# A change to a kernel

A Trainium2 kernel in Tile. Each change is traced through the code before it is run; then its result is given, and at the end why.

## The inputs

From the reference program:

~~~python
D_MODEL = 2048
BATCH = 1
SEQ = 256
DEPTH = 1
D_CONV = D_MODEL // 2
CONV_GROUPS = 16
CONV_WIDTH = 3
D_ATTN = D_MODEL - D_CONV
N_HEADS = 8
HEAD_DIM = D_ATTN // N_HEADS
D_MIX = D_CONV + D_ATTN
D_IN = 4 * D_CONV + 4 * D_ATTN
MOBA_BLOCK = 256
MOBA_TOPK = 3
Q_CHUNK = 64
EPS = 1e-6
CONV_WIDTH_2 = D_MODEL // 2
CONV_KERNEL = 31
SSM_WIDTH = D_MODEL // 2
SSM_GROUP = 16
SSM_GROUPS = SSM_WIDTH // SSM_GROUP
SSM_STATE = 64
N_BRANCHES = 2
IN_WIDTH = 2 * CONV_WIDTH_2 + SSM_WIDTH + N_BRANCHES * D_MODEL
PEER_HEADS = 8
PEER_KEYS = 128
PEER_EXPERTS = PEER_KEYS * PEER_KEYS
PEER_QDIM = 256
PEER_HALF = PEER_QDIM // 2
PEER_TOPK = 16
PEER_TOKEN_BLOCK = 128
RMS_EPS = 1e-6
LN_EPS = 1e-5
DT_MIN = 1e-3
DT_MAX = 1e-1
_drawn_inputs = setup_inputs
def setup_inputs(seed=0):
    out = dict(first_inputs(seed))
    for name, value in second_inputs(seed + 1).items():
        if name != "x":
            out[name + "_2"] = value
    return out
def setup_inputs(seed=0):
    import zlib
    import numpy as np
    out = dict(_drawn_inputs(seed))
    spreads = {}
    factors = {'norm_mix_2': 3.772,
     'b_gate_2': 26.162,
     'conv_b_dw_2': 13.373,
     'conv_ln_g_2': 13.105,
     'conv_ln_b_2': 24.348,
     'ssm_a_re_2': 64.0,
     'ssm_a_im_2': 19.653,
     'ssm_log_dt_2': 20.602,
     'ssm_b_re_2': 31.662,
     'ssm_b_im_2': 31.44,
     'ssm_c_re_2': 32.6,
     'ssm_c_im_2': 30.749,
     'norm_final_2': 20.167,
     'norm_ffn_2': 13.841}
    for name, (base, spread) in spreads.items():
        noise = np.random.default_rng([zlib.crc32(name.encode()), seed]).standard_normal(out[name].shape)
        drawn = base * np.exp(spread * noise) if base else spread * noise
        out[name] = __import__('jax').numpy.asarray(drawn.astype(out[name].dtype))
    for name, factor in factors.items():
        out[name] = (out[name] * factor).astype(out[name].dtype)
    return out
~~~

## The kernel

This version passes the check below. Parts that the changes do not touch are left out, as marked.

~~~python
from contextlib import ExitStack
import numpy as np
import concourse.bass as bass
import concourse.tile as tile
from concourse import mybir
from concourse._compat import with_exitstack
from concourse.masks import make_identity
F32 = mybir.dt.float32
F32R = mybir.dt.float32r
U32 = mybir.dt.uint32
I32 = mybir.dt.int32
AF = mybir.ActivationFunctionType
ALU = mybir.AluOpType
AX = mybir.AxisListType
P = 128
T = 256
D = 2048
KT = 16
NH = 8
EPS = 1e-6
LN_EPS = 1e-5
NEG = -1e30
GROUPS = [(0, 32), (32, 32), (64, 32)]
NS_ = 96
NT = T - NS_
TPS = 2048 // NT
def FV(ap):
    return ap.bitcast(F32)
PCOLS = [
# ... lines 30 to 33 left out
NPAR = sum(n for _, n in PCOLS)
class Weave:
    def __init__(self):
        self.gens = []
        self.free = []
        self.fine = []
        self.paced = []
        self.pace, self.paced_credit = 0.76 * 2350, 0
        self.credit = 0
        self.fine_credit = 0
    def add(self, gen, free=False):
        (self.free if free else self.gens).append(gen)
# ... lines 46 to 65 left out
    def run_paced(self):
        for gen in list(self.paced):
            self.paced_credit = min(self.paced_credit + self.pace, self.pace)
            while self.paced_credit > 0:
                try:
                    cost = next(gen)
                except StopIteration:
                    self.paced.remove(gen)
                    break
                if cost is None:
                    break
                self.paced_credit -= cost
    def run_fine(self, budget):
        self.fine_credit = min(self.fine_credit + budget, budget)
        for gen in list(self.fine):
            while self.fine_credit > 0:
                try:
                    self.fine_credit -= next(gen)
                except StopIteration:
                    self.fine.remove(gen)
                    break
    def drain(self):
        while self.gens or self.free or self.fine:
            self.credit = 0
            self.run_fine(1e9)
            self.run(1e9)
        self.credit = 0
    def finish(self, gen):
        for _ in gen:
            pass
        for q in (self.gens, self.free, self.fine, self.paced):
            if gen in q:
                q.remove(gen)
@with_exitstack
def body(ctx, tc, xT, par, wst, kst, bblk, cblk, gfin, uexp, vexp, out):
    nc = tc.nc
    big = ctx.enter_context(tc.tile_pool(name="big", bufs=1))
    psp = ctx.enter_context(tc.tile_pool(name="psp", bufs=1, space=bass.MemoryType.PSUM))
    drp = ctx.enter_context(tc.tile_pool(name="drp", bufs=1, space=bass.MemoryType.DRAM))
    ctx.enter_context(tc.manual_schedule())
    S = {}
    def slots(ks, dt=F32):
        for k in ks:
            S[k] = big.tile([P, 1024 if k in (24, 25) else 2048], dt, tag=f"s{k}", name=f"s{k}")
        return [S[k] for k in ks]
    B = [psp.tile([P, 512], F32, name=f"b{i}") for i in range(8)]
    prm = big.tile([P, NPAR], F32, name="prm")
    ident = big.tile([P, P], F32, name="ident")
    onesm = big.tile([P, P], F32, name="onesm")
    mask = big.tile([P, P], F32, name="mask")
    small = big.tile([P, 128], F32, name="small")
    col, o = {}, 0
    for nm, n in PCOLS:
        col[nm] = prm[:, o:o + n]
        o += n
    RAW, HI, LO = slots(range(0, 3)), slots(range(3, 6), F32R), slots(range(6, 8), F32R)
    slots([24, 25])
    LDH, LDL = 2, 1
    WU = 192
# ... lines 125 to 130 left out
    EARLY = []
    w_free, w_slot = [], {}
    def raw_of(i):
        return RAW[i % 3] if i < WU else EARLY[i - WU] if i < WU + 3 else S[w_slot[i]]
    def raw_free(i):
        if i < WU:
            return i - 3 < ws["lo"]
        if i < WU + 3:
            return bool(EARLY)
        if i < WU + 6:
            return i - 6 < ws["lo"]
        return bool(w_free)
    def w_release(i):
        k = w_slot.pop(i, None)
        if k is not None:
            w_free.append(k)
    def w_load():
        i = ws["dma"]
        if i >= WU + 3:
            w_slot[i] = i - WU - 3 if i < WU + 6 else w_free.pop(0)
        src, dst_view = order[i]
        nc.sync.dma_start(dst_view(raw_of(i)), src)
        ws["dma"] += 1
    def w_hi():
        i = ws["hi"]
        if i not in whole:
            nc.scalar.activation(hi_of(i), raw_of(i), AF.Copy)
        ws["hi"] += 1
    def w_lo():
        i = ws["lo"]
        if i not in whole:
            nc.vector.tensor_tensor(out=lo_of(i), in0=raw_of(i), in1=FV(hi_of(i)), op=ALU.subtract)
        ws["lo"] += 1
    def w_loads():
        while ws["dma"] < len(order) and raw_free(ws["dma"]):
            w_load()
    def w_ahead(i):
        last = len(order) - 1
        w_loads()
        while ws["lo"] <= min(i + LDL, last) and ws["dma"] > ws["lo"]:
            if ws["hi"] <= ws["lo"]:
                w_hi()
            w_lo()
            w_loads()
        while ws["hi"] <= min(i + LDH, last) and ws["dma"] > ws["hi"]:
            w_hi()
# ... lines 177 to 186 left out
    TMPS = S[24]
    NRING = 4
    free_units = [S[25][:, k * T:(k + 1) * T] for k in range(4)]
    free_pairs = []
    def tmp():
        k = tcur["n"]
        tcur["n"] = (k + 1) % NRING
        return TMPS[:, k * T:(k + 1) * T]
    def hold(n=1):
        return (free_units if n == 1 else free_pairs).pop(0)
    def drop(ap, n=1):
        (free_units if n == 1 else free_pairs).append(ap)
    def step(mm, evac, budget=2600.0, fine=0.0):
        i = ws["n"]
        while pend:
            pend.pop(0)()
        w_ahead(i)
        parts = mm(raw_of(i)) if i in whole else mm(hi_of(i), lo_of(i))
        for _ in parts or ():
            weave.run_fine(fine)
        ws["n"] += 1
        if i in whole:
            w_release(i)
        pend.append(evac)
        weave.run(budget)
        weave.run_paced()
    def flush():
        while pend:
            pend.pop(0)()
    def mm_k(ps, wh, wl, xs, ks, start, stop, woff=0):
        n = len(ks)
        for j, k in enumerate(ks):
            a, b = wh[:, woff + j * P:woff + (j + 1) * P], wl[:, woff + j * P:woff + (j + 1) * P]
            xh, xl = xs(k)
            nc.tensor.matmul(ps, a, xh, start=(start and j == 0), stop=False)
            nc.tensor.matmul(ps, a, xl, start=False, stop=False)
            nc.tensor.matmul(ps, b, xh, start=False, stop=(stop and j == n - 1))
    def mm_perm(ps, wh, wl, xs, perm):
        for j, k in enumerate(perm):
            a, b = wh[:, k * P:(k + 1) * P], wl[:, k * P:(k + 1) * P]
            xh, xl = xs(k)
            nc.tensor.matmul(ps, a, xh, start=(j == 0), stop=False)
            nc.tensor.matmul(ps, a, xl, start=False, stop=False)
            nc.tensor.matmul(ps, b, xh, start=False, stop=(j == len(perm) - 1))
            if j % 4 == 3:
                yield
    def mm_wide(ps, wh, wl, xs2, perm):
        if ps.shape[-1] == T:
            yield from mm_perm(ps, wh, wl, lambda k: (xs2(k)[:, :T], xs2(k)[:, T:]), perm)
            return
        for j, k in enumerate(perm):
            a, b = wh[:, k * P:(k + 1) * P], wl[:, k * P:(k + 1) * P]
            x2 = xs2(k)
            nc.tensor.matmul(ps, a, x2, start=(j == 0), stop=False)
            nc.tensor.matmul(ps[:, :T], b, x2[:, :T], start=False, stop=(j == len(perm) - 1))
            if j % 4 == 3:
                yield
    def total(ps, dst=None):
        if ps.shape[-1] == T:
            return ps
        t = tmp()
        nc.scalar.activation(t, ps[:, T:], AF.Copy)
        dst = t if dst is None else dst
        nc.vector.tensor_tensor(out=dst, in0=ps[:, :T], in1=t, op=ALU.add)
        return dst
    def copy_to(ps, dst):
        if ps.shape[-1] == T:
            nc.scalar.activation(dst, ps, AF.Copy)
        else:
            total(ps, dst)
        return dst
    def hl2(slots):
        def f(k):
            return slots[k // 4][:, (k % 4) * 512:(k % 4 + 1) * 512]
        return f
    def hl_view(slots):
        def f(k):
            s = slots[k // 4]
            o = (k % 4) * 512
            return s[:, o:o + T], s[:, o + T:o + 512]
        return f
    def t_view(slots):
        def f(k):
            return slots[k // 8][:, (k % 8) * T:(k % 8 + 1) * T]
        return f
    def split_to(src, xh, xl):
        nc.scalar.activation(xh, src, AF.Copy)
        nc.vector.tensor_tensor(out=xl, in0=src, in1=FV(xh), op=ALU.subtract)
# ... lines 275 to 278 left out
        nc.vector.tensor_scalar(m, ps, scale, eps, op0=ALU.mult, op1=ALU.add)
# ... lines 280 to 291 left out
    rbuf = big.tile([P, T], F32, name="rbuf")
    NS = [B[6][:, 0:64], B[7][:, 0:64]]
    sqsum = big.tile([P, T], F32, name="sqsum")
    def sum_tokens(sq, start, stop):
        for tt in range(2):
            nc.tensor.matmul(NS[tt], sq[:, tt * P:(tt + 1) * P], onesm[:, 0:64], start=start, stop=stop)
    def need_sqrt():
        nc.scalar.activation(small[:, 127:128], eps_t, AF.Sqrt)
    def norm_rb(fill=None):
        c = small[:, 96:106]
        m, s, r, u = c[:, 0:2], c[:, 2:4], c[:, 4:6], c[:, 6:8]
        V = nc.vector
# ... lines 304 to 319 left out
    def norm_hl(xv, gain, hv, scratch, fill=None):
        V = nc.vector
# ... lines 322 to 361 left out
    xv = t_view(x_s)
# ... lines 363 to 375 left out
    NB = B[7]
# ... lines 377 to 390 left out
    MB = [0]
    banks = [0, 1, 2]
    def mmbank():
        MB[0] = (MB[0] + 1) % len(banks)
        return B[banks[MB[0]]][:, :T]
    def mmbank2(wide=True):
        MB[0] = (MB[0] + 1) % len(banks)
        b = B[banks[MB[0]]]
        return b if wide else b[:, :T]
    AUX = [0]
    def aux():
        AUX[0] = (AUX[0] + 1) % 2
        return B[3 + AUX[0]]
# ... lines 404 to 406 left out
        def f():
            q = copy_to(ps, sl(q_s, j))
            sq = hold()
            nc.scalar.activation(sq, q, AF.Square)
            def g():
                yield None
                for tt in range(2):
                    nc.tensor.matmul(B[5 + tt][:, j * 64:(j + 1) * 64], sq[:, tt * P:(tt + 1) * P], onesm[:, 0:64],
                                     start=True, stop=True)
                drop(sq)
            weave.add(g(), True)
        return f
    def ev_k(ps, j):
        def f():
            k = copy_to(ps, sl(k_s, j))
            sq = hold()
            nc.scalar.activation(sq, k, AF.Square)
            def g():
                yield None
                pk = aux()[:, :T]
                nc.tensor.matmul(pk, onesm, sq, start=True, stop=True)
                drop(sq)
                yield None
                s = tmp()
                nc.scalar.activation(s, pk, AF.Sqrt, scale=1.0 / P, bias=eps_t)
                r = tmp()
                nc.vector.reciprocal(r, s)
                nc.vector.scalar_tensor_tensor(
                    out=sl(k_s, j), in0=sl(k_s, j), scalar=kvec, in1=r, op0=ALU.mult, op1=ALU.mult)
                yield 2200
            weave.add(g(), True)
        return f
    def ev_v(ps, j):
        def f():
            vt = hold()
            copy_to(ps, vt)
            def g():
                yield None
                pv = NB[:, (j % 2) * T:(j % 2 + 1) * T]
                for tt in range(2):
                    nc.tensor.transpose(pv[:, tt * P:(tt + 1) * P], vt[:, tt * P:(tt + 1) * P], ident)
                drop(vt)
                yield None
                nc.scalar.activation(sl(v_s, j), pv, AF.Copy)
            weave.add(g(), True)
        return f
    ATN = B[6]
    def q_scale():
        yield None
        yield None
        t0 = small[:, 24:40]
        for tt in range(2):
            nc.scalar.activation(t0[:, tt * 8:tt * 8 + 8], B[5 + tt].rearrange("p (h c) -> p h c", h=8)[:, :, 0],
                                 AF.Sqrt, scale=1.0 / P, bias=eps_t)
        nc.vector.reciprocal(rq, t0)
        nc.vector.tensor_scalar(rq, rq, P ** -0.5, None, op0=ALU.mult)
# ... lines 463 to 511 left out
    def ev_copy(ps, dst):
        def f():
            copy_to(ps, dst)
        return f
    def ev_c(ps, j):
        def f():
            u = sl(u_s, j)
            nc.vector.tensor_tensor(out=u, in0=total(ps), in1=u, op=ALU.mult)
            def g():
                w = [col["convw"][:, j * 3 + k:j * 3 + k + 1] for k in range(3)]
                t = tmp()
                nc.vector.tensor_scalar(t, u, w[2], None, op0=ALU.mult)
                nc.vector.scalar_tensor_tensor(
                    out=t[:, 1:], in0=u[:, :T - 1], scalar=w[1], in1=t[:, 1:], op0=ALU.mult, op1=ALU.add)
                nc.vector.scalar_tensor_tensor(
                    out=t[:, 2:], in0=u[:, :T - 2], scalar=w[0], in1=t[:, 2:], op0=ALU.mult, op1=ALU.add)
                nc.scalar.activation(u, t, AF.Copy)
                yield 1300
            weave.add(g(), True)
        return f
    SQB = B[6][:, T:512]
    def ev_b(ps, j):
        def f():
            u = sl(u_s, j)
            nc.vector.tensor_tensor(out=u, in0=total(ps), in1=u, op=ALU.mult)
            sq = hold()
            nc.scalar.activation(sq, u, AF.Square)
            def g():
                yield None
                nc.tensor.matmul(SQB, onesm, sq, start=(j == 0), stop=(j == 7))
                drop(sq)
                if j == 7:
                    yield None
                    yield from rstd(SQB, 1.0 / 1024, EPS, rconv)
            weave.add(g(), True)
        return f
    rconv = big.tile([P, T], F32, name="rconv")
    def ev_z(ps, src, gain, r, j, k):
        def f():
            z = tmp()
            nc.scalar.activation(z, total(ps, z), AF.Silu)
            u = sl(src, j)
            nc.vector.scalar_tensor_tensor(
                out=u, in0=u, scalar=gain[:, j:j + 1], in1=r, op0=ALU.mult, op1=ALU.mult)
            nc.vector.tensor_tensor(out=u, in0=u, in1=z, op=ALU.mult)
            split_to(u, *yv(k))
        return f
    decay = big.tile([P, 32], F32, name="decay")
    pi2 = small[:, 63:64]
    cpr3 = [S[23][:, k * 1024:(k + 1) * 1024].rearrange("p (s c) -> p s c", s=32) for k in range(2)]
    tabd = drp.tile([32, P, 2, T], F32, name="tabd")
    nc.gpsimd.memset(pi2, float(np.pi / 2))
    def ssm_params():
        sp = S[15]
        cnt = [0]
        V = nc.vector
        def new(n=32):
            o = cnt[0]
            cnt[0] += n
            return sp[:, o:o + n]
        def ts(out, a, s1, op0, s2=None, op1=None):
            if op1 is None:
                V.tensor_scalar(out, a, s1, None, op0=op0)
            else:
                V.tensor_scalar(out, a, s1, s2, op0=op0, op1=op1)
        def tt(out, a, b, op):
            V.tensor_tensor(out=out, in0=a, in1=b, op=op)
        MAGIC = 12582912.0
        A, M_, SU = ALU.add, ALU.mult, ALU.subtract
# ... lines 581 to 639 left out
        G = nc.gpsimd.tensor_tensor
# ... lines 641 to 697 left out
        ps = mmbank2(1)
# ... lines 699 to 716 left out
    def residual_step(ps, j, xsv, ysv, perm, then=lambda j: None, last=lambda f: f()):
# ... lines 718 to 729 left out
                def f():
                    sum_tokens(sqsum, True, False)
                    sum_tokens(sq, False, True)
                    drop(sq)
# ... lines 734 to 740 left out
        ps = mmbank2(1 and j < KT - 1)
# ... lines 742 to 744 left out
    xd = drp.tile([2, P, 2048], F32, name="xd")
# ... lines 746 to 750 left out
    def bload(ct):
        nc.scalar.dma_start(bexp[ct % 2], bblk[ct])
# ... lines 753 to 761 left out
    WB, YB, LB = B[2:6], B[6], B[7]
    ncre = S[25].rearrange("p (s c) -> p s c", s=32)
    def tload(s):
        nc.scalar.dma_start(tabs[s % 4].rearrange("p (c t) -> p c t", c=2), tabd[s])
    def ssm():
# ... lines 767 to 772 left out
        M_, A, SU = ALU.mult, ALU.add, ALU.subtract
        for it in range(19):
# ... lines 775 to 795 left out
            if it >= 4 and it % 2 == 0:
                ct = (it - 4) // 2
                nc.vector.scalar_tensor_tensor(
                    out=sl(uA, ct), in0=sl(uA, ct), scalar=col["ssmd"][:, ct:ct + 1],
                    in1=YB[:, :T], op0=M_, op1=A)
            if 2 <= it < 16:
                tload(2 * it)
                tload(2 * it + 1)
            if 1 <= it < 17:
# ... lines 805 to 831 left out
                yield 3100
            else:
                yield None
        free_units.extend(units)
    def conv():
        for cp in range(4):
            while conv_ready[0] <= 2 * cp + 1:
                yield None
            cts = (2 * cp, 2 * cp + 1)
            w = lambda ct, k: col["cwdw"][:, ct * 31 + k:ct * 31 + k + 1]
            for ct in cts:
                nc.scalar.activation(sl(acc, ct), sl(glu, ct), AF.Identity, scale=w(ct, 30),
                                     bias=col["cbdw"][:, ct:ct + 1])
            for k in range(29, -1, -1):
                sh = 30 - k
# ... lines 847 to 860 left out
        for ct in range(9):
            if ct < 8:
                a = sl(acc, ct)
                nc.vector.tensor_tensor(out=a, in0=a, in1=mu, op=ALU.subtract)
                while not free_units:
                    yield None
                sq = hold()
# ... lines 868 to 877 left out
        yield from rstd(LB[:, T:], 1.0 / 1024, LN_EPS, rconv)
        cvs.extend(slots([20, 23], F32R))
        cv = hl_view(cvs)
        for ct in range(8):
# ... lines 882 to 885 left out
        for ct in range(8):
            a = sl(acc, ct)
            nc.scalar.activation(a, a, AF.Silu, scale=col["lng"][:, ct:ct + 1], bias=col["lnb"][:, ct:ct + 1])
        yield 0
        yield None
        for ct in range(8):
            nc.scalar.activation(cv(ct)[0], sl(acc, ct), AF.Copy)
            if ct in (3, 7):
                yield 0
# ... lines 895 to 900 left out
    def z_split():
        while ssm_gen in weave.gens:
            yield None
        z_s.extend(slots([19, 22], F32R))
        zv = hl_view(z_s)
        for ct in range(8):
# ... lines 907 to 909 left out
        for ct in range(8):
            nc.scalar.activation(zv(ct)[0], sl(uA, ct), AF.Copy)
            if ct == 3:
                yield 0
# ... lines 914 to 925 left out
    def ev_u(ps, j):
        def f():
            nc.scalar.activation(sl(uA, j), ps, AF.Copy)
            ssm_ready[0] += 1
        return f
    def ev_glu(ps, j):
        def f():
            s = tmp()
            nc.scalar.activation(s, ps, AF.Sigmoid)
            nc.vector.tensor_tensor(out=sl(glu, j), in0=sl(glu, j), in1=s, op=ALU.mult)
            conv_ready[0] += 1
        return f
    def ev_gate(ps, dst, j):
        def f():
            nc.scalar.activation(dst, ps, AF.Sigmoid, bias=col["bgate"][:, j:j + 1])
        return f
    allk = range(KT)
    mix = lambda: 4200.0 if ssm_gen in weave.gens else 3100.0
    proj = lambda ps: lambda wh, wl: mm_perm(ps, wh, wl, hv, allk)
    ps, ps2 = mmbank(), mmbank()
    first_tiles([ps, ps2], hv, [ev_u(ps, 0), ev_u(ps2, 1)])
    for j in range(2, 8):
        ps = mmbank()
        step(proj(ps), ev_u(ps, j), mix())
    for j in range(8):
        ps = mmbank()
        step(proj(ps), ev_copy(ps, sl(glu, j)), mix())
        ps = mmbank()
        step(proj(ps), ev_glu(ps, j), mix())
    for j in range(32):
        ps = mmbank()
        if j == 24:
            weave.finish(ssm_gen)
        step(proj(ps), ev_gate(ps, (g0 if j < 16 else g1)(j % 16), j), mix())
    weave.finish(z_gen)
    flush()
    mv, zv = hl_view(h_s), hl_view(z_s)
    x_s = slots([8, 9])
    xv = t_view(x_s)
    for c in range(2):
        nc.gpsimd.dma_start(x_s[c], xd[c])
    banks[:] = [0, 1, 2, 3]
    def ev_vg(pss, j):
        def f():
            s = tmp()
            nc.scalar.activation(s, pss[1], AF.Sigmoid)
            nc.vector.tensor_tensor(out=s, in0=pss[0], in1=s, op=ALU.mult)
            nc.vector.tensor_tensor(out=g1(j), in0=s, in1=g1(j), op=ALU.mult)
        return f
    def ev_co(pss, j):
        def f():
            for k in range(2):
                e = 2 * j + k
                nc.vector.tensor_tensor(out=g0(e), in0=pss[k], in1=g0(e), op=ALU.mult)
                nc.vector.tensor_tensor(out=g0(e), in0=g0(e), in1=g1(e), op=ALU.add)
                split_to(g0(e), *mv(e))
        return f
    def two(pss, xs):
        def f(wh, wl):
            for k in range(2):
                mm_k(pss[k], wh, wl, xs, range(8), True, True, woff=k * 1024)
        return f
# ... lines 988 to 996 left out
    def split_x(j):
        if not p_s:
            p_s.extend(slots(range(14, 18), F32R))
        xh, xl = hl_view(p_s)(j)
        g = col["gffn"][:, j:j + 1]
        nc.scalar.activation(xh, xv(j), AF.Copy, scale=g)
        nc.vector.scalar_tensor_tensor(out=xl, in0=xv(j), scalar=g, in1=FV(xh), op0=ALU.mult, op1=ALU.subtract)
    weave.drain()
    for j in range(KT):
        ps = mmbank2(1 and j < KT - 1)
        residual_step(ps, j, xv, hl2(h_s), allk, split_x, last_sum.append)
    banks[:] = [0, 1, 2]
    pv = hl_view(p_s)
    allk = range(KT)
    qbuf = []
    rb_s = sqsum
    def ev_pq(ps, j):
        def f():
            q_ready[j] = qbuf[j % 4]
            nc.vector.tensor_tensor(out=q_ready[j], in0=ps, in1=rb_s, op=ALU.mult)
        return f
    q_ready = {}
    ps = mmbank()
    step(lambda wh, wl: mm_perm(ps, wh, wl, pv, allk), ev_pq(ps, 0), 0)
    last_sum.pop(0)()
    slots([11, 12, 13, 18, 19, 20, 21, 22, 23])
    qbuf.extend(S[12][:, k * T:(k + 1) * T] for k in range(4))
    rb = norm_rb()
    nc.scalar.activation(rb_s, rb, AF.Copy)
    xd2 = drp.tile([2, P, 2048], F32, name="xd2")
    xrow = drp.tile([NS_, D], F32, name="xrow")
    hrow = drp.tile([NS_, D], F32, name="hrow")
    ysum = drp.tile([64, D], F32, name="ysum")
    NSP = 6
    STAY = [16, 16, 16, 16]
    assert 16 * NSP + sum(STAY) == NT
    gd = drp.tile([16, P, NSP, 8, 16], F32, name="gd")
    for c in range(2):
        nc.gpsimd.dma_start(xd2[c], x_s[c])
    def transpose(pb, view, dst, q):
        for d in range(4):
            nc.tensor.transpose(pb[:, d * P:(d + 1) * P], view(4 * q + d)[:, 0:P], ident)
        return lambda: nc.scalar.activation(dst[:, q * 512:(q + 1) * 512], pb, AF.Copy)
    n_s = [S[20], S[21]]
    nv = t_view(n_s)
    scor = [S[22], S[23]]
    keys, scr = S[13], S[11]
    nc.sync.dma_start(keys, kst)
    free_pairs.clear()
    ring = [14, 15, 16, 17, 8]
    def act_at(i):
        s = S[ring[i // TPS % len(ring)]]
        return s[:, i % TPS * NT:(i % TPS + 1) * NT]
    iota = big.tile([P, P], F32, name="iota")
    ones_i = scr[:, 0:P].bitcast(I32)
    nc.gpsimd.iota(ones_i, pattern=[[1, P]], base=0, channel_multiplier=0)
    nc.gpsimd.tensor_copy(iota, ones_i)
    def normed():
        for k in range(KT):
            nc.vector.scalar_tensor_tensor(
                out=nv(k), in0=xv(k), scalar=col["gffn"][:, k:k + 1], in1=rb_s, op0=ALU.mult, op1=ALU.mult)
            if k % 4 == 3:
                transpose(B[6 + k // 4 % 2], xv, S[19], k // 4)()
                yield 1900
        EARLY.extend(slots([8, 9, 10]))
        nc.gpsimd.dma_start(xrow, S[19][0:NS_, :])
        w_loads()
        weave.add(tr_gen, True)
    def transposes():
        for q in range(4):
            f = transpose(B[6 + q % 2], nv, S[18], q)
            yield None
            f()
        nc.gpsimd.dma_start(hrow, S[18][0:NS_, :])
        rows(0)
    tr_gen = transposes()
    gT, i1T, i2T, ngT = hold(), hold(), hold(), hold()
    def scores():
        for h in range(NH):
            while len(q_ready) < 2 * h + 2:
                yield None
            pb = B[3 + h % 2]
            for tt in range(2):
                for c in range(2):
                    o = (tt * 2 + c) * P
                    nc.tensor.matmul(pb[:, o:o + P], q_ready[2 * h + c][:, tt * P:(tt + 1) * P],
                                     keys[:, (2 * h + c) * P:(2 * h + c + 1) * P], start=True, stop=True)
            yield None
            for tt in range(2):
                nc.scalar.activation(sl(scor[tt], h), pb[:, tt * T:(tt + 1) * T], AF.Copy)
            s_ready[0] += 1
    s_ready = [0]
    o_ = [0]
    def cut(n):
        o_[0] += n
        return scr[:, o_[0] - n:o_[0]]
# ... lines 1093 to 1103 left out
    def top16(vals, inds, src, work):
        V = nc.vector
        return [
            lambda: V.max(out=vals[:, 0:8], in_=src),
            lambda: V.max_index(out=inds[:, 0:8], in_max=vals[:, 0:8], in_values=src),
            lambda: V.match_replace(out=work, in_to_replace=vals[:, 0:8], in_values=src, imm_value=-3.0e38),
            lambda: V.max(out=vals[:, 8:16], in_=work),
            lambda: V.max_index(out=inds[:, 8:16], in_max=vals[:, 8:16], in_values=work)]
    flat = lambda ap: ap.rearrange("p h k -> p (h k)")
    LCOL = [0, 64, 128]
    ids = mask.bitcast(U32)
    by_part = lambda ap, hs: ap.rearrange("p (q h j) -> p h q j", q=4, h=8)[:, hs]
    parts4 = lambda ap: ap.rearrange("p h (q j) -> p h q j", q=4)
    def number(h):
        hs = slice(h, h + 4)
        nc.vector.scalar_tensor_tensor(out=ab[:, 0, hs], in0=idx[:, 0, hs], scalar=float(P), in1=idx[:, 1, hs],
                                       op0=ALU.mult, op1=ALU.add)
        nc.vector.tensor_copy(by_part(ids, hs), parts4(ab[:, 0, hs]))
    def hand_to(c, g, k0=0, k1=None):
        t0, n = GROUPS[g]
        Q = P // n
        K = P // Q
        k1 = K if k1 is None else k1
        src = abr[:, P:2 * P] if c else ids
        dst = rbuf[:, LCOL[g] + c * K:LCOL[g] + c * K + K]
        dst = dst if c else dst.bitcast(U32)
        for q in range(Q):
            nc.gpsimd.dma_start(dst[n * q:n * q + n, k0:k1], src[t0:t0 + n, K * q + k0:K * q + k1])
    told = set()
    def picks(tt, h):
        V = nc.vector
        hs = slice(h, h + 4)
        V.tensor_copy(ixf[:, hs], ix[:, hs])
        V.tensor_scalar(abu[:, 0, hs], pos[:, hs], 4, None, op0=ALU.logical_shift_right)
# ... lines 1138 to 1150 left out
    def topk():
        V = nc.vector
        for tt in range(2):
# ... lines 1154 to 1193 left out
            if tt == 0:
                V.tensor_copy(by_part(abr[:, P:2 * P], slice(0, 8)), parts4(gat))
                for g in range(len(GROUPS)):
                    hand_to(1, g)
                told.add("gates")
            yield None
            pb = B[5]
            for n, src in enumerate((gat, idx[:, 0], idx[:, 1])):
                nc.tensor.transpose(pb[:, n * P:(n + 1) * P], flat(src), ident)
            yield None
            for n, dst in enumerate((gT, i1T, i2T)):
                nc.scalar.activation(dst[:, tt * P:(tt + 1) * P], pb[:, n * P:(n + 1) * P], AF.Copy)
            nc.scalar.activation(ngT[:, tt * P:(tt + 1) * P], pb[:, 0:P], AF.Copy, scale=-1.0)
            yield None
        weave.fine.append(gb_gen)
    stg = [S[23], S[11]]
    kept = []
    GB = [B[6], B[7]]
    oh = [[S[22][:, (8 * n + k) * P:(8 * n + k + 1) * P] for k in range(8)] for n in range(2)]
    pend_g = []
    def stage(n):
        return stg[n % 2] if n < NSP else kept[n - NSP]
    def by_expert(n):
        return stage(n).rearrange("p (i t) -> p i t", i=P)
    def gbuild():
        retired.update([13, 18])
        free_b[:] = [b for b in free_b if b not in retired]
        kept.extend(slots([9]) + [stg[0], None, None])
        for t4 in range(NT // 4):
            pb = GB[t4 % 2]
            t = NS_ + t4 * 4
            if t4 == 4 * (NSP + 2):
                while retired & set(flying):
                    next(sp_gen)
                kept[2:4] = slots([18, 13])
            nc.vector.tensor_tensor(
                out=S[22][:, (t % 8) * P:(t % 8 + 4) * P].rearrange("p (t j) -> p t j", t=4),
                in0=iota[:, None, :].to_broadcast([P, 4, P]),
                in1=i2T[:, t:t + 4, None].to_broadcast([P, 4, P]), op=ALU.is_equal)
            for q in range(4):
                o, tq = oh[1][(t + q) % 8], slice(t + q, t + q + 1)
                if q < 2:
                    nc.scalar.activation(o, iota, AF.Abs, scale=-1.0, bias=i1T[:, tq])
                    nc.scalar.activation(o, o, AF.Relu, scale=ngT[:, tq], bias=gT[:, tq])
                else:
                    nc.vector.tensor_scalar(o, iota, i1T[:, tq], gT[:, tq], op0=ALU.is_equal, op1=ALU.mult)
            yield 1350
            pend_g.append((t4, pb))
            if len(pend_g) > 1:
                gmm(*pend_g.pop(0))
            if t4 == 4 * NSP + 5:
                gload(0, nc.scalar)
                gload(1, nc.scalar)
        while pend_g:
            gmm(*pend_g.pop(0))
            yield 500
    def gmm(t4, pb):
        n = t4 // 4
        sg = by_expert(n).rearrange("p i t -> p t i")
        for q in range(4):
            t = NS_ + t4 * 4 + q
            nc.tensor.matmul(pb[:, q * P:(q + 1) * P], oh[0][t % 8], oh[1][t % 8], start=True, stop=True)
        nc.scalar.activation(sg[:, (t4 % 4) * 4:(t4 % 4) * 4 + 4, :],
                             pb.rearrange("p (t i) -> p t i", t=4), AF.Copy)
        if t4 % 4 == 3 and n < NSP:
            nc.scalar.dma_start(gd[:, :, n].rearrange("b p i t -> p b i t"),
                                by_expert(n).rearrange("p (b i) t -> p b i t", b=16))
    gblk = lambda b: S[11][:, b % 2 * 1024:b % 2 * 1024 + NSP * P].rearrange("p (n i t) -> p n i t", n=NSP, i=8)
    def gload(b, eng):
        eng.dma_start(gblk(b), gd[b])
    def weigh(i):
        a = act_at(i)
        a3 = a[:, 0:16 * NSP].rearrange("p (n t) -> p n t", n=NSP)
        nc.vector.tensor_tensor(out=a3, in0=a3, in1=gblk(i // 8)[:, :, i % 8, :], op=ALU.mult)
        t0 = 16 * NSP
        for n, w in enumerate(STAY):
            r = a[:, t0:t0 + w]
            nc.vector.tensor_tensor(out=r, in0=r, in1=by_expert(NSP + n)[:, i, :], op=ALU.mult)
            t0 += w
        if i % 8 == 7 and i // 8 + 2 < 16:
            gload(i // 8 + 2, nc.gpsimd)
    x_rep, gaddr = S[19], rbuf.bitcast(U32)
    AHEAD = 4
# ... lines 1277 to 1279 left out
    for j in range(len(batches) + 1):
# ... lines 1281 to 1283 left out
        for kind, m in pair:
            if 0 <= m < len(batches):
                items += [(kind, batches[m][0], batches[m][1] + k) for k in range(4)]
    free_b, flying, retired = [], [], set()
    DCOL = [0, 32, 64]
    n_gathered = [0]
    def gathers():
        while free_b and n_gathered[0] < len(items):
            kind, g, k = items[n_gathered[0]]
            if "all" not in told and not ("first" in told and g == 0 and k < 16):
                return
            b = free_b.pop(0)
            nc.gpsimd.indirect_dma_start(
                out=S[b][:], out_offset=None, in_=uexp if kind == "u" else vexp,
                in_offset=bass.IndirectOffsetOnAxis(ap=gaddr[:, LCOL[g] + k:LCOL[g] + k + 1], axis=0))
            flying.append(b)
            n_gathered[0] += 1
    def rows(g):
        t0, n = GROUPS[g]
        for q in range(P // n):
            nc.gpsimd.dma_start(x_rep[n * q:n * q + n, :], hrow[t0:t0 + n, :])
    def sp_start():
        assert ws["n"] == WU
        slots([6, 5, 7, 18, 3, 4])
        free_b.extend([6, 5, 7, 18])
        w_free.extend([3, 4])
        gathers()
        weave.paced.append(sp_gen)
    def sparse():
        V = nc.vector
# ... lines 1314 to 1317 left out
        V.memset(sel, 0.0)
        V.tensor_reduce(out=sel[:, 64:96], in_=ident.rearrange("p (q t) -> p t q", t=32), axis=AX.X, op=ALU.add)
        late, sums = [], []
        acc_s = None
        for m, (kind, g, k) in enumerate(items):
            t0, n = GROUPS[g]
            while n_gathered[0] <= m or (kind == "v" and "gates" not in told):
                gathers()
                yield None
# ... lines 1327 to 1329 left out
            if kind == "u":
                V.tensor_tensor_reduce(out=buf, in0=buf, in1=x_rep, scale=1.0, scalar=0.0,
                                       op0=ALU.mult, op1=ALU.add, accum_out=dots_[:, k:k + 1])
                if k % 4 == 3:
                    late.append((m + 2, acts[:, k - 3:k + 1], dots_[:, k - 3:k + 1]))
            else:
                a = acts[:, k:k + 1]
                if k % 4 == 0:
                    a4, o = acts[:, k:k + 4], LCOL[g] + n + k
                    V.tensor_tensor(out=a4, in0=a4, in1=rbuf[:, o:o + 4], op=ALU.mult)
                assert k or not chunks
                if g == 0 and k == 0:
                    acc_s = slots([10])[0]
                if k == 0:
                    V.tensor_scalar(acc_s, buf, a, None, op0=ALU.mult)
                else:
                    V.scalar_tensor_tensor(out=acc_s, in0=buf, scalar=a, in1=acc_s, op0=ALU.mult, op1=ALU.add)
            while late and m >= late[0][0]:
                _, dst, src = late.pop(0)
                nc.scalar.activation(dst, src, AF.Gelu_apprx_tanh)
            if b not in retired:
                free_b.append(b)
            if more and s_ready[0] == NH:
                slots(more)
                free_b.extend(more)
                more = []
            gathers()
# ... lines 1357 to 1360 left out
            if sums and m == sums[0][0] and g < 3:
                chunks.extend((sums[0][1], c, acc_s) for c in range(4))
                sums.pop(0)
            if kind == "u" and g == 2 and k == n - 1:
                y, z = slots([15, 16])
                nc.gpsimd.dma_start(y[0:NS_, :], xrow)
                nc.gpsimd.dma_start(z[0:64, :], ysum)
            yield 2350
        y, z = y[0:NS_, :], z[0:NS_, :]
        V.tensor_tensor(out=y[0:64, :], in0=y[0:64, :], in1=z[0:64, :], op=ALU.add)
        yield 1000
        while not u_done[0]:
            yield None
        for c in range(4):
            nc.tensor.matmul(B[c % 2][0:NS_, :], sel, acc_s[:, c * 512:(c + 1) * 512], start=True, stop=True)
            r = y[64:NS_, c * 512:(c + 1) * 512]
            V.tensor_tensor(out=r, in0=r, in1=B[c % 2][64:NS_, :], op=ALU.add)
            if c % 2:
                yield 1000
        while not gf_there[0]:
            yield None
        c = small[0:NS_, 40:50]
        nc.scalar.activation(z, y, AF.Square, accum_out=c[:, 0:1])
        V.tensor_tensor(out=y, in0=y, in1=gf[0:NS_, :], op=ALU.mult)
        yield 2350
        rstd_col(c[:, 0:1], c)
        yield None
        nc.scalar.activation(y, y, AF.Copy, scale=c[:, 3:4])
        nc.gpsimd.dma_start(out[0:NS_, :], y)
    sel, u_done = prm[:, 0:NS_], [False]
    chunks = []
    def join_chunk(b):
        if not chunks:
            return
        g, c, acc_s = chunks.pop(0)
        r = slice(c * 512, (c + 1) * 512)
        nc.tensor.matmul(b[0:32, :], sel[:, 64:96], acc_s[:, r], start=True, stop=True)
        nc.scalar.activation(acc_s[0:32, r], b[0:32, :], AF.Copy)
        if c == 3:
            nc.scalar.dma_start(ysum[32 * g:32 * g + 32, :], acc_s[0:32, :])
    def rstd_col(ssq, c):
        V = nc.vector
        m, s, r, u = [c[:, n:n + 1] for n in range(1, 5)]
        m, r, s, u = m, u, s, r
        V.tensor_scalar(m, ssq, 1.0 / D, EPS, op0=ALU.mult, op1=ALU.add)
        nc.scalar.activation(s, m, AF.Sqrt)
        V.reciprocal(r, s)
        V.tensor_tensor(out=u, in0=r, in1=r, op=ALU.mult)
        V.tensor_tensor(out=u, in0=u, in1=m, op=ALU.mult)
        V.tensor_scalar(u, u, -0.5, 1.5, op0=ALU.mult, op1=ALU.add)
        V.tensor_tensor(out=u, in0=r, in1=u, op=ALU.mult)
# ... lines 1412 to 1422 left out
    assert sorted(steps) == sorted((k, i) for k in "uv" for i in range(P))
    for n, (kind, i) in enumerate(steps):
        order.append((wst[WU + i] if kind == "u" else vexp[i * P:(i + 1) * P, :], plain))
    whole.update(range(WU, WU + 2 * P))
    TOP = 3000.0
    nm_gen = normed()
    weave.gens.insert(0, nm_gen)
    for j in range(1, KT):
        ps = mmbank()
        step(lambda wh, wl: mm_perm(ps, wh, wl, pv, allk), ev_pq(ps, j), TOP)
    sp_start()
    banks[:] = [0, 1]
    MB[0] = 0
    slots([14, 15, 16, 17])
    def u_step(i, budget, fine=0.0):
        ps = B[i % 2][:, :NT]
        def mm(raw):
            for k in range(KT):
                nc.tensor.matmul(ps, raw[:, k * P:(k + 1) * P], nv(k)[:, NS_:T], start=(k == 0), stop=(k == KT - 1))
                if k % 4 == 3:
                    yield
        step(mm, lambda: nc.scalar.activation(act_at(i), ps, AF.Gelu_apprx_tanh), budget, fine)
    acc = [B[2 + d // 3][:, (d % 3) * NT:(d % 3 + 1) * NT] for d in range(KT)]
    def open_sums():
        z = slots([22], F32R)[0][:, 0:512]
        nc.gpsimd.memset(FV(z), 0.0)
        for b in range(6):
            w = NT * min(3, KT - 3 * b)
            nc.tensor.matmul(B[2 + b][:, 0:w], z[:, 0:P], z[:, 0:w], start=True, stop=False)
    def v_products(i, raw, ds):
        for d in ds:
            nc.tensor.matmul(acc[d], raw[:, d * P:(d + 1) * P], act_at(i), start=False,
                             stop=(i == P - 1 and (d % 3 == 2 or d == KT - 1)))
    def v_step(i, budget):
        def mm(raw):
            for d in range(0, KT, 4):
                v_products(i, raw, range(d, d + 4))
                yield
        step(mm, lambda: None, budget)
        n_v[0] += 1
    for i in range(NU0):
        if i == 1:
            weave.finish(tr_gen)
        if i == 4 * TPS:
            slots([8])
        u_step(i, 3300.0, 4200.0 / 4)
    for g in (sc_gen, tk_gen, gb_gen):
        weave.finish(g)
    open_sums()
    slots([22])
    free_b.append(22)
    LAST = 2
    n_weighed = 0
    for kind, i in steps[NU0:-LAST]:
        if kind == "u":
            u_step(i, 0.0)
            if i == P - 1:
                flush()
                u_done[0] = True
                xq = slots([20, 21])
                nc.gpsimd.dma_start(xq[0][:, 0:8 * NT].rearrange("p (d t) -> p d t", d=8),
                                    xd2[0].rearrange("p (d t) -> p d t", d=8)[:, :, NS_:T])
                nc.gpsimd.dma_start(xq[0][:, 8 * NT:9 * NT], xd2[1][:, NS_:T])
                nc.gpsimd.dma_start(xq[1][:, 0:7 * NT].rearrange("p (d t) -> p d t", d=7),
                                    xd2[1].rearrange("p (d t) -> p d t", d=8)[:, 1:8, NS_:T])
            continue
        while n_weighed <= min(i + 2, P - 1):
            weigh(n_weighed)
            n_weighed += 1
        if i == P - 14:
            gf = slots([17])[0]
            nc.gpsimd.dma_start(gf, gfin.to_broadcast([P, D]))
        if i == P - 12:
            need_sqrt()
            gf_there[0] = True
        v_step(i, 0.0)
        join_chunk(B[(NU0 + i + 1) % 2])
    while n_weighed < P:
        weigh(n_weighed)
        n_weighed += 1
    weave.finish(sp_gen)
    flush()
    n0 = ws["n"]
    w_ahead(n0 + LAST - 1)
    ws["n"] += LAST
    zs = slots([9, 23])
    rows_o = slots([10, 19])
    junk = slots([12])[0]
    TB = [B[0], B[1]]
    toks = [(0, P), (P, NT)]
    cols_ = [small[:, 60 + 10 * n:70 + 10 * n] for n in range(2)]
    sq = [small[:, 80 + 10 * n:80 + 10 * n + 6] for n in range(2)]
    jobs = []
    def join(b):
        ds = range(3 * b, min(3 * b + 3, KT))
        z = zs[b // 3][:, (b % 3) * 3 * NT:((b % 3) * 3 + len(ds)) * NT]
        w = len(ds) * NT
        x0 = xq[b // 3][:, (b % 3) * 3 * NT:(b % 3) * 3 * NT + w]
        nc.vector.tensor_tensor(out=z, in0=B[2 + b][:, 0:w], in1=x0, op=ALU.add)
        return ds, z
    def turn(b, ds, z):
        for n, (t0, t1) in enumerate(toks):
            pt = TB[n][0:t1 - t0, 0:len(ds) * P]
            for j in range(len(ds)):
                nc.tensor.transpose(pt[:, j * P:(j + 1) * P], z[:, j * NT + t0:j * NT + t1], ident)
            r = slice(3 * b * P, 3 * b * P + len(ds) * P)
            nc.scalar.activation(junk[0:t1 - t0, r], pt, AF.Square, accum_out=sq[n][0:t1 - t0, b:b + 1])
            nc.vector.tensor_tensor(out=rows_o[n][0:t1 - t0, r], in0=pt, in1=gf[0:t1 - t0, r], op=ALU.mult)
    prev = None
    for b in range(6):
        for i in range(LAST):
            v_products(P - LAST + i, raw_of(n0 + i), range(3 * b, min(3 * b + 3, KT)))
        if prev is not None:
            turn(*prev)
        prev = (b, *join(b))
    turn(*prev)
    for n, (t0, t1) in enumerate(toks):
        c = cols_[n][0:t1 - t0]
        nc.vector.tensor_reduce(out=c[:, 0:1], in_=sq[n][0:t1 - t0, :], axis=AX.X, op=ALU.add)
        rstd_col(c[:, 0:1], c)
        o = rows_o[n][0:t1 - t0, :]
        dst = out[NS_ + t0:NS_ + t1, :]
        nc.scalar.activation(o[:, 0:1024], o[:, 0:1024], AF.Copy, scale=c[:, 3:4])
        nc.sync.dma_start(dst[:, 0:1024], o[:, 0:1024])
        nc.vector.tensor_scalar(o[:, 1024:2048], o[:, 1024:2048], c[:, 3:4], None, op0=ALU.mult)
        nc.sync.dma_start(dst[:, 1024:2048], o[:, 1024:2048])
def wtiles(w):
    k, e = w.shape
    return w.reshape(k // P, P, e // P, P).transpose(2, 1, 0, 3).reshape(e // P, P, k)
def cols(v):
    return v.reshape(-1, P).T
def layout(i):
    f = {k: np.asarray(v) for k, v in i.items()}
    par = {
# ... lines 1557 to 1564 left out
        "ldt": cols(np.repeat(f["ssm_log_dt_2"][0], 64)),
        "ssmd": cols(f["ssm_d_2"][0]), "gffn": cols(f["norm_ffn_2"][0]),
    }
    par = np.concatenate([par[n] for n, _ in PCOLS], axis=1)
# ... lines 1569 to 1591 left out
_INS = ["xT", "par", "wst", "kst", "bblk", "cblk", "gfin", "uexp", "vexp"]
def kernel(**inputs):
# ... lines 1594 to 1598 left out
    for name in _INS:
        a = np.ascontiguousarray(laid[name])
        arrays[f"in_{name}_dram"] = a
        args.append(nc.dram_tensor(f"in_{name}_dram", a.shape, mybir.dt.from_np(a.dtype), kind="ExternalInput").ap())
    args.append(nc.dram_tensor("out_0_dram", (T, D), F32, kind="ExternalOutput").ap())
# ... lines 1604 to 1608 left out
~~~

## The check

Each version is built for the chip and then run in the instruction-level simulator with its race detector on. The run must end, and the outputs must be finite and agree with the reference within bounds. A version can fail by a data race, a semaphore race, a deadlock, NaN or inf, wrong values, a read of memory that it has not written, or a refusal by the build. The simulator fills memory that was never written with NaN and refuses most reads of bytes that still belong to an earlier tile. Tile gives a tile its slot at its first write; tiles of one tag take their slots in the order in which the code first writes them, while other ready work may be reordered; a deadlock over slots is found when the kernel is built.

## Change 1, to the kernel above

~~~diff
--- before.py
+++ after.py
@@ -1027,18 +1027,19 @@
     xrow = drp.tile([NS_, D], F32, name="xrow")
     hrow = drp.tile([NS_, D], F32, name="hrow")
     ysum = drp.tile([64, D], F32, name="ysum")
-    NSP = 6
-    STAY = [16, 16, 16, 16]
+    NSP = 5
+    STAY = [16, 16, 16, 16, 8, 8]
     assert 16 * NSP + sum(STAY) == NT
     gd = drp.tile([16, P, NSP, 8, 16], F32, name="gd")
     for c in range(2):
         nc.gpsimd.dma_start(xd2[c], x_s[c])
     def transpose(pb, view, dst, q):
         for d in range(4):
-            nc.tensor.transpose(pb[:, d * P:(d + 1) * P], view(4 * q + d)[:, 0:P], ident)
-        return lambda: nc.scalar.activation(dst[:, q * 512:(q + 1) * 512], pb, AF.Copy)
+            nc.tensor.transpose(pb[0:NS_, d * P:(d + 1) * P], view(4 * q + d)[:, 0:NS_], ident)
+        return lambda: nc.scalar.activation(dst[0:NS_, q * 512:(q + 1) * 512], pb[0:NS_, :], AF.Copy)
     n_s = [S[20], S[21]]
-    nv = t_view(n_s)
+    nd = lambda k: S[20 + k // 12][:, k % 12 * NT:(k % 12 + 1) * NT]
+    nr = lambda k: S[21][:, 640 + k * NS_:640 + (k + 1) * NS_] if k < 14 else S[12][:, 1024 + (k - 14) * NS_:1024 + (k - 13) * NS_]
     scor = [S[22], S[23]]
     keys, scr = S[13], S[11]
     nc.sync.dma_start(keys, kst)
@@ -1053,8 +1054,10 @@
     nc.gpsimd.tensor_copy(iota, ones_i)
     def normed():
         for k in range(KT):
-            nc.vector.scalar_tensor_tensor(
-                out=nv(k), in0=xv(k), scalar=col["gffn"][:, k:k + 1], in1=rb_s, op0=ALU.mult, op1=ALU.mult)
+            for out_, ts in ((nd(k), slice(NS_, T)), (nr(k), slice(0, NS_))):
+                nc.vector.scalar_tensor_tensor(
+                    out=out_, in0=xv(k)[:, ts], scalar=col["gffn"][:, k:k + 1], in1=rb_s[:, ts],
+                    op0=ALU.mult, op1=ALU.mult)
             if k % 4 == 3:
                 transpose(B[6 + k // 4 % 2], xv, S[19], k // 4)()
                 yield 1900
@@ -1064,7 +1067,7 @@
         weave.add(tr_gen, True)
     def transposes():
         for q in range(4):
-            f = transpose(B[6 + q % 2], nv, S[18], q)
+            f = transpose(B[6 + q % 2], nr, S[18], q)
             yield None
             f()
         nc.gpsimd.dma_start(hrow, S[18][0:NS_, :])
@@ -1216,12 +1219,13 @@
     def by_expert(n):
         return stage(n).rearrange("p (i t) -> p i t", i=P)
     def gbuild():
-        retired.update([13, 18])
-        free_b[:] = [b for b in free_b if b not in retired]
-        kept.extend(slots([9]) + [stg[0], None, None])
+        kept.extend(slots([9]) + [stg[0], None, None, S[24], S[21][:, 640:640 + 8 * P]])
         for t4 in range(NT // 4):
             pb = GB[t4 % 2]
             t = NS_ + t4 * 4
+            if t4 == 4 * NSP:
+                retired.update([13, 18])
+                free_b[:] = [b for b in free_b if b not in retired]
             if t4 == 4 * (NSP + 2):
                 while retired & set(flying):
                     next(sp_gen)
@@ -1247,13 +1251,19 @@
         while pend_g:
             gmm(*pend_g.pop(0))
             yield 500
+    def piece(t4):
+        n, t = min(t4 // 4, NSP + 4), t4 * 4
+        if n < NSP + 4:
+            return n, t % 16
+        t -= 16 * n
+        return n + t // 8, t % 8
     def gmm(t4, pb):
-        n = t4 // 4
+        n, t1 = piece(t4)
         sg = by_expert(n).rearrange("p i t -> p t i")
         for q in range(4):
             t = NS_ + t4 * 4 + q
             nc.tensor.matmul(pb[:, q * P:(q + 1) * P], oh[0][t % 8], oh[1][t % 8], start=True, stop=True)
-        nc.scalar.activation(sg[:, (t4 % 4) * 4:(t4 % 4) * 4 + 4, :],
+        nc.scalar.activation(sg[:, t1:t1 + 4, :],
                              pb.rearrange("p (t i) -> p t i", t=4), AF.Copy)
         if t4 % 4 == 3 and n < NSP:
             nc.scalar.dma_start(gd[:, :, n].rearrange("b p i t -> p b i t"),
@@ -1438,7 +1448,7 @@
         ps = B[i % 2][:, :NT]
         def mm(raw):
             for k in range(KT):
-                nc.tensor.matmul(ps, raw[:, k * P:(k + 1) * P], nv(k)[:, NS_:T], start=(k == 0), stop=(k == KT - 1))
+                nc.tensor.matmul(ps, raw[:, k * P:(k + 1) * P], nd(k), start=(k == 0), stop=(k == KT - 1))
                 if k % 4 == 3:
                     yield
         step(mm, lambda: nc.scalar.activation(act_at(i), ps, AF.Gelu_apprx_tanh), budget, fine)
@@ -1479,12 +1489,12 @@
             if i == P - 1:
                 flush()
                 u_done[0] = True
-                xq = slots([20, 21])
-                nc.gpsimd.dma_start(xq[0][:, 0:8 * NT].rearrange("p (d t) -> p d t", d=8),
-                                    xd2[0].rearrange("p (d t) -> p d t", d=8)[:, :, NS_:T])
-                nc.gpsimd.dma_start(xq[0][:, 8 * NT:9 * NT], xd2[1][:, NS_:T])
-                nc.gpsimd.dma_start(xq[1][:, 0:7 * NT].rearrange("p (d t) -> p d t", d=7),
-                                    xd2[1].rearrange("p (d t) -> p d t", d=8)[:, 1:8, NS_:T])
+                xq = slots([20]) + [S[21]]
+                by_d = lambda ap: ap.rearrange("p (d t) -> p d t", t=NT)
+                rows_x = [xd2[c].rearrange("p (d t) -> p d t", d=8)[:, :, NS_:T] for c in range(2)]
+                nc.gpsimd.dma_start(by_d(xq[0][:, 0:8 * NT]), rows_x[0])
+                nc.gpsimd.dma_start(by_d(xq[0][:, 8 * NT:12 * NT]), rows_x[1][:, 0:4])
+                nc.gpsimd.dma_start(by_d(xq[1][:, 0:4 * NT]), rows_x[1][:, 4:8])
             continue
         while n_weighed <= min(i + 2, P - 1):
             weigh(n_weighed)
@@ -1517,7 +1527,7 @@
         ds = range(3 * b, min(3 * b + 3, KT))
         z = zs[b // 3][:, (b % 3) * 3 * NT:((b % 3) * 3 + len(ds)) * NT]
         w = len(ds) * NT
-        x0 = xq[b // 3][:, (b % 3) * 3 * NT:(b % 3) * 3 * NT + w]
+        x0 = xq[b // 4][:, (b % 4) * 3 * NT:(b % 4) * 3 * NT + w]
         nc.vector.tensor_tensor(out=z, in0=B[2 + b][:, 0:w], in1=x0, op=ALU.add)
         return ds, z
     def turn(b, ds, z):
~~~

### Trace

1. The diff, in order.
   - a. `NSP` 6→5 and `STAY` to six widths. This alters `gd`, `gblk` and `weigh`.
   - b. `transpose` works on 96 token columns, writing `pb[0:NS_]` and `dst[0:NS_]`.
   - c. `nv` is replaced by `nd` (160 dense tokens, S20 and S21) and `nr` (96 sparse tokens, S21 tail and S12).
   - d. `normed` writes both parts; `transposes` reads `nr`.
   - e. `gbuild`: retirement of 13 and 18 moves to `t4 == 4 * NSP`; `kept` gains S24 and `S[21][:, 640:1664]`.
   - f. `piece` gives stage and column; `gmm` uses it.
   - g. `u_step` reads `nd(k)`.
   - h. `xq` becomes a new S20 plus the old S21; `join` indexes by `b // 4`.

2. Sums and shapes of a. NT = 256-96 = 160. 16*5 + (64+16) = 160, so the assertion holds. `gd` is [16,128,5,8,16]. `gblk(b)` takes 5*128 = 640 columns at 0 or 1024 and splits as n=5, i=8, t=16, matching `gd[b]`. Both halves lie inside S11's 2048 columns.

3. Transpose. The input is [128,96], the identity [128,128], the output [96,128], which agrees with `out = in.T @ identity`. Four outputs of 128 fp32 columns fill one 2 KiB bank. The evacuation reads only `pb[0:NS_, :]`, all written. Are rows 96..127 of S19 or S18 read later? `xrow` and `hrow` take `[0:NS_, :]`, and `rows(0)` writes all four 32-row parts of `x_rep` from `hrow`. No unwritten row is read.

4. Addresses of `nd` and `nr`. `nd(0)` = S20[0:160], `nd(11)` = S20[1760:1920], `nd(12)` = S21[0:160], `nd(15)` = S21[480:640]. `nr(0)` = S21[640:736], `nr(13)` = S21[1888:1984], `nr(14)` = S12[1024:1120], `nr(15)` = S12[1120:1216]. Does S12 collide with `qbuf`? That list is `S[12][:, k * T:(k + 1) * T]` for four k, ending at 1024. The ranges are disjoint. S12 was made by `slots([11, 12, 13, ...])` before `normed` runs.
   Each `normed` trip k writes both parts, with `in0` and `in1` sliced by the same `ts` (160 or 96 wide). The operands are SBUF fp32 and start at partition 0, so no quadrant mismatch arises.
   Could S12 be handed out while `nr(14)` is pending? `more` is not printed. `weave.finish(tr_gen)` at i == 1 makes sure that the transposes have ended, and sparse items need `told` from top-k. A new tile of this one-slot tag (`bufs=1`) waits for the old tile's readers in any case.

5. `piece` by hand. t4=0: n=0, column 0. t4=19: n=4, 76%16 = 12. t4=20: n=5, column 0. t4=35: n=8, 140%16 = 12. t4=36: n=min(9,9)=9, t=144-144=0, giving (9,0). t4=37: (9,4). t4=38: (10,0). t4=39: (10,4). So stage 9 holds tokens 144..151 and stage 10 holds 152..159. `weigh` walks t0 = 80, 96, 112, 128, 144, 152 with widths 16,16,16,16,8,8, reading stages 5..10. The token numbering matches.

6. Stage memory. Stages 0, 2, 4 are S23; 1 and 3 are S11; `kept` gives 5=S9, 6=S23, 7=S18, 8=S13, 9=S24, 10=S21 part. S24 is 1024 columns wide, so `by_expert(9)` with i=128 gives t=8; the S21 slice is also 1024 wide. Replacing `kept[2:4]` by two tiles keeps positions 4 and 5.
   - Stage 6 reuses S23 after stage 4's DMA to `gd`, issued in gmm(19); gmm(24) writes later and Tile orders this write after that read.
   - `gload(0)` and `gload(1)` come at t4 = 25. The last `gd` write was issued in gmm(19), run at t4 = 20, and the last S11 stage is 3. Reads of `gd` depend on tracked writes. On DMAs the Trainium skill's DMA page says two are ordered only by a completion wait, which Tile inserts through the tile dependency.

7. Does anything still use S24? It is `TMPS`, handed out by `tmp()`. Printed callers are the evacuations of the projections, gates and convolution, finished before the PEER part; `ev_pq`, `scores`, `gbuild`, `rstd_col` and `weigh` do not call it. Parts of `topk`, `picks` and `sparse` are left out. The first two end before `weave.fine.append(gb_gen)`, so only a long-lived S24 view in `sparse` would matter, and no printed line shows one.

8. S21 shared three ways. The tail held `nr` until `tr_gen` finished, at i == 1 at the latest; gmm(38) writes 640:1664 afterwards, while `u_step` reads 0:640. At the last u step, DMA writes `xq[1][:, 0:4 * NT]` = 0:640, after all `nd` reads were issued, and that write-after-read is within one tile, so it is tracked. Stage 10 at 640:1664 is untouched, as `weigh` still needs it. S21 is never re-slotted after this; S20 is, and `nd` has no later reader.

9. `xq` against `join`. b=0..3 take S20 at 0, 480, 960, 1440 (d = 0..11); b=4 takes S21[0:480] (d = 12..14), b=5 S21[480:640] (d = 15). The loads put `rows_x[0]` d 0..7 at 0:1280, `rows_x[1][:, 0:4]` d 8..11 at 1280:1920, and d 12..15 at S21[0:640]. Shapes are [128,8,160] and [128,4,160] on both sides.

10. Retirement. Formerly 13 and 18 were withdrawn at the start; now at t4 = 20, with 28 the point where they are taken. Can `next(sp_gen)` hang or run out? A retired buffer in `flying` is an item not yet consumed, so the generator is not finished; at this point gates and ids have been handed over, and every forced call progresses through items in order. After t4 = 20 a consumed buffer is not re-added (`if b not in retired`). `gbuild` runs from `run_fine`, `sp_gen` from `run_paced`, so `sp_gen` is not already running when `gbuild` calls `next(sp_gen)`. At 28, `slots([18, 13])` comes after the readers were emitted, and stage 7's first write is gmm(28), which is later still.
   Does the sparse work run too far ahead? The forced calls add at most the items in flight, about half a dozen. `slots([15, 16])` belongs to the last u item of group 2, item about 188 of 192. At 0.76 item per step that is about step 247, past the top-k start delay. Six items earlier is about eight steps, when `act_at` rows up to 95 (S15, S16) have long been consumed. The assertion on `chunks` depends on left-out lines of the item order; the shift is small.

11. Weighing. No printed line yields a fault. The riskiest new accesses are stage 9 in S24 and stage 10 in S21's tail; the second closes by `weave.finish(tr_gen)` at i == 1 and by `xq[1][:, 0:4 * NT]` stopping at 640, the first by the absence of live `tmp()` views in the printed code after the gates. The residual risk lies in the left-out `sparse` set-up and the altered sparse pacing. The forecast is a pass.

Verdict before the run: it passes the check (chance of passing: 80 in 100).

### Result

The version passed the check. It also gave the right result on a Trainium2 chip.

## Why change 1 passed

A near version deadlocked:

~~~text
DeadlockException: Deadlock detected!
Tile s21_16707 (needed by I-16710, InstDMACopy from kernel.py::1496) is waiting for a slot of tag 's21' (without tag= or offset=, a tile's tag is its name) of pool 'big' (bufs=1); all of that tag's slots are held by s21_10163.
If the tiles on a line above must be live at the same time, raise bufs= for their tag or give some of them another tag.
  line 1614, in kernel: with tile.TileContext(nc) as tc:
~~~

From that version to this one:

~~~diff
--- before.py
+++ after.py
@@ -1220,5 +1220,5 @@
         return stage(n).rearrange("p (i t) -> p i t", i=P)
     def gbuild():
-        kept.extend([stg[0]] + slots([9]) + [None, None, S[24], S[21][:, 640:640 + 8 * P]])
+        kept.extend(slots([9]) + [stg[0], None, None, S[24], S[21][:, 640:640 + 8 * P]])
         for t4 in range(NT // 4):
             pb = GB[t4 % 2]
@@ -1490,10 +1490,10 @@
                 flush()
                 u_done[0] = True
-                xq = slots([20, 21])
-                nc.gpsimd.dma_start(xq[0][:, 0:8 * NT].rearrange("p (d t) -> p d t", d=8),
-                                    xd2[0].rearrange("p (d t) -> p d t", d=8)[:, :, NS_:T])
-                nc.gpsimd.dma_start(xq[0][:, 8 * NT:9 * NT], xd2[1][:, NS_:T])
-                nc.gpsimd.dma_start(xq[1][:, 0:7 * NT].rearrange("p (d t) -> p d t", d=7),
-                                    xd2[1].rearrange("p (d t) -> p d t", d=8)[:, 1:8, NS_:T])
+                xq = slots([20]) + [S[21]]
+                by_d = lambda ap: ap.rearrange("p (d t) -> p d t", t=NT)
+                rows_x = [xd2[c].rearrange("p (d t) -> p d t", d=8)[:, :, NS_:T] for c in range(2)]
+                nc.gpsimd.dma_start(by_d(xq[0][:, 0:8 * NT]), rows_x[0])
+                nc.gpsimd.dma_start(by_d(xq[0][:, 8 * NT:12 * NT]), rows_x[1][:, 0:4])
+                nc.gpsimd.dma_start(by_d(xq[1][:, 0:4 * NT]), rows_x[1][:, 4:8])
             continue
         while n_weighed <= min(i + 2, P - 1):
@@ -1528,5 +1528,5 @@
         z = zs[b // 3][:, (b % 3) * 3 * NT:((b % 3) * 3 + len(ds)) * NT]
         w = len(ds) * NT
-        x0 = xq[b // 3][:, (b % 3) * 3 * NT:(b % 3) * 3 * NT + w]
+        x0 = xq[b // 4][:, (b % 4) * 3 * NT:(b % 4) * 3 * NT + w]
         nc.vector.tensor_tensor(out=z, in0=B[2 + b][:, 0:w], in1=x0, op=ALU.add)
         return ds, z
~~~

`weigh` reads all six kept stages for every expert block. After the change, `by_expert(NSP + n)` for n = 5 is stage 10, at `S[21][:, 640:640 + 8 * P]`, columns 640 to 1664 of S21. The last u step must place the residual rows while later `weigh` calls still need that stage.

The line that keeps this right is `xq = slots([20]) + [S[21]]`. It takes a fresh tile only for S20 and writes the old S21 tile in `xq[1][:, 0:4 * NT]`, columns 0 to 640. Those columns held `nd(12)` to `nd(15)`, whose u-step reads were already issued.

The near version had `xq = slots([20, 21])`. Its second tile is `s21_16707`, first written by the DMA I-16710, and the message says the only slot (`bufs=1`) is held by `s21_10163`. That holder is the tile that `nd(12)` to `nd(15)` and stage 10 share: no printed line takes a new S21 tile between `slots([11, 12, 13, 18, 19, 20, 21, 22, 23])` and this one. The swapped order in `kept` also differs between the two versions, but it only exchanges S23 and S9 as stages 5 and 6 and does not touch tag `s21`.

The rule comes from the message and the check: a tile takes its slot at its first write, and the slot must be free. The holder's remaining readers come after that DMA in the code. Likely the cycle runs through the Pool queue, where `gload(i // 8 + 2, nc.gpsimd)` or gathers follow the DMA; the message does not name it.

In the kernel before change 1 the same `slots([20, 21])` was safe because no stage lived in S21.

The trace in hindsight. Step 8 decided it: stage 10 stays "untouched, as `weigh` still needs it", the DMA ends at column 640, and "S21 is never re-slotted after this". It did not say that a re-slot would deadlock, which the near run shows.

Step 7 rested on left-out parts of `sparse` for live `tmp()` views. Step 10 rested on the left-out item order for its "about 188 of 192", and on unprinted steps for when `act_at` rows are consumed. The simulator pass settles those doubts for the built schedule, and the separate chip run gave the right result.

To carry over. When a change parks long-lived data in the spare columns of an existing tile in a one-slot tag, check every later `slots` call on that tag: under `tc.manual_schedule()`, its first write must not come before the parked data's last reader if that reader depends on work that follows the write in its engine's queue.
